# A change to a kernel

A Trainium2 kernel in raw Bass. Each change is traced through the code before it is run; then its result is given, and at the end why.

## The inputs

From the reference program:

~~~python
D_MODEL = 1024
BATCH = 1
SEQ = 256
DEPTH = 2
GRID_W = 64
CTX_LEN = 256
RET_HEADS = 4
RET_DK = 128
RET_DV = 256
RET_CHUNK = 128
RET_GAMMA_EXP0 = 5
NA_HEADS = 8
NA_DH = 64
NA_KH_MAX = 8
NA_KW = 16
FOU_GROUPS = 4
FOU_DG = 128
N_BRANCH = 3
D_FF = 2816
ROPE_BASE = 10000.0
LN_EPS = 1e-6
RET_QK_W = RET_HEADS * RET_DK
RET_V_W = RET_HEADS * RET_DV
NA_W = NA_HEADS * NA_DH
FOU_W = FOU_GROUPS * FOU_DG
SPLIT_SIZES = (RET_QK_W, RET_QK_W, RET_V_W, RET_V_W, NA_W, NA_W, NA_W, FOU_W, N_BRANCH * D_MODEL)
SPLIT_POINTS = tuple(sum(SPLIT_SIZES[:i + 1]) for i in range(len(SPLIT_SIZES) - 1))
D_IN = sum(SPLIT_SIZES)
DEEPNORM_ALPHA = (2 * DEPTH) ** 0.25
DEEPNORM_BETA = (8 * DEPTH) ** -0.25
kernel_name = 'hybrid_retention_natten_fnet_prefix_trunk'
~~~

The reference program's inputs, by name, type and shape:

~~~text
x: float32 [1, 256, 1024]
c: float32 [1, 1024]
ctx: float32 [1, 256, 1024]
c_ctx: float32 [1024]
ada_w: float32 [2, 1024, 9216]
ada_b: float32 [2, 9216]
ln_w: float32 [2, 3, 1024]
ln_b: float32 [2, 3, 1024]
ffa_w1: float32 [2, 1024, 2816]
ffa_w3: float32 [2, 1024, 2816]
ffa_w2: float32 [2, 2816, 1024]
mix_w_in: float32 [2, 1024, 8192]
ret_decay_logit: float32 [2, 2, 4]
ret_gn_w: float32 [2, 1024]
ret_gn_b: float32 [2, 1024]
ret_w_out: float32 [2, 1024, 1024]
na_rpb: float32 [2, 8, 15, 31]
na_w_out: float32 [2, 512, 1024]
fou_w_out: float32 [2, 512, 1024]
mix_w_o: float32 [2, 1024, 1024]
ffb_w1: float32 [2, 1024, 2816]
ffb_w3: float32 [2, 1024, 2816]
ffb_w2: float32 [2, 2816, 1024]
~~~

## The kernel

This version passes the check below. Parts that the changes do not touch are left out, as marked.

~~~python
import itertools
from contextlib import ExitStack
import concourse.bass as bass
from concourse import mybir
F32 = mybir.dt.float32
F32R = mybir.dt.float32r
ALU = mybir.AluOpType
ACT = mybir.ActivationFunctionType
AXX = mybir.AxisListType.X
P = 128
D = 1024
KD = D // P
SEQ = CTX = 256
TOK = SEQ + CTX
NT = TOK // P
LT = SEQ // P
DEPTH = 2
FF = 2816
KF = FF // P
GRID_W = 64
ROWS = SEQ // GRID_W
RH, DK, DV = 4, 128, 256
NH, DH = 8, 64
FG = 4
RPB_R, RPB_C = 15, 31
TAB = 128
EPS = 1e-6
ALPHA = float((2 * DEPTH) ** 0.25)
C_RQ, C_RK, C_RV, C_RG = 0, 512, 1024, 2048
C_NQ, C_NK, C_NV, C_FU, C_GT = 3072, 3584, 4096, 4608, 5120
RING = 4
TAIL = RING
UN = 1024
FFN_IT = KF // 2
SUBS = 3 * DEPTH
AR = 2
FFN_ADA = (2, 1, 1, 2, 1, 1, 0) * 3 + (0,)
N_FIRST = 2 * KD
N_FFN = FFN_IT * 4
def plan():
    at, u = {}, 0
    def put(name, n):
        nonlocal u
        at[name] = u
        u += n
    put("first", N_FIRST)
    for l in range(DEPTH):
        put(("w13", 3 * l), N_FFN)
        put(("w2", 3 * l), KF)
        put(("ret_in", l), 4 * 4)
        put(("rv", l), 8)
        put(("fu", l), 4)
        put(("na_in", l), 2 * 4)
        put(("nv", l), 4)
        put(("merge", l), 8 * 5)
        put(("wo", l), 8)
        put(("w13", 3 * l + 2), N_FFN)
        put(("w2", 3 * l + 2), KF)
    at["end"] = u
    return at
def trunk(nc, io, out):
    AT = plan()
    END = AT["end"]
    ctx = ExitStack()
    with ctx:
        def sem(name):
            return ctx.enter_context(nc.semaphore(name))
        def sb(name, shape, dt=F32, scope=ctx):
            return scope.enter_context(nc.sbuf_tensor(name, shape, dt))
        ps = ctx.enter_context(nc.psum_tensor("ps", [P, 8, 512], F32))
# ... lines 71 to 83 left out
        c2 = sb("c2", [P, 2, KD])
# ... lines 85 to 93 left out
        raw = sb("raw", [P, RING, UN])
# ... lines 95 to 102 left out
        def transition(scope):
            return (sb("lnw" + scope.tag, [P, D], scope=scope), sb("lnb" + scope.tag, [P, D], scope=scope),
                    sb("tA" + scope.tag, [P, 2, D], scope=scope), sb("tB" + scope.tag, [P, NT, D], scope=scope))
# ... lines 106 to 151 left out
        tab = nc.dram_tensor("rpb_table", [DEPTH, NH, RPB_R, TAB], F32).ap()
        loaded = [sem(f"loaded{i}") for i in range(RING)]
        w_rounded, w_split, unit_done = sem("w_rounded"), sem("w_split"), sem("unit_done")
        c_in, ident_in, const_in, pad_zero, pad_in, tab_in, dist_in, dft_in, adab_in = [
            sem(n) for n in ("c_in", "ident_in", "const_in", "pad_zero", "pad_in", "tab_in", "dist_in", "dft_in", "adab_in")]
        x_in, tables_set, c_sig, c_silu = [sem(n) for n in ("x_in", "tables_set", "c_sig", "c_silu")]
        lg_abs, lg_exp, lg_ready = sem("lg_abs"), sem("lg_exp"), sem("lg_ready")
        ada_loaded = [sem(f"ada_loaded{i}") for i in range(AR)]
        ada_step, adab_turned, adab_copied, adab_ready = [sem(n) for n in ("ada_step", "adab_turned", "adab_copied", "adab_ready")]
        gbias_in, first_mm, ada_mm, gate_ready, mods_ready = [sem(n) for n in ("gbias_in", "first_mm", "ada_mm", "gate_ready", "mods_ready")]
# ... lines 162 to 181 left out
        def tiles(i):
            return NT if i < SUBS - 2 else LT
        def htiles(i):
            return NT if i < SUBS - 1 else LT
        def post0(i):
            return sum(tiles(j) for j in range(i))
        def pre0(i):
            return sum(htiles(j) for j in range(i))
        def y0(i):
            return sum(tiles(j) - 1 for j in range(i))
        def width(i):
            return tiles(i) * P
        def mid(l):
            return TOK if l < DEPTH - 1 else SEQ
        ffns = [i for i in range(SUBS) if i % 3 != 1]
        def ff0(i):
            return KF * ffns.index(i)
        def stage0(i):
            return sum(KF if j % 3 != 1 else KD for j in range(i))
        IN_A = 28
        r_items = [[(h, s) for h in range(RH) for s in range(2 if l < DEPTH - 1 else 1)] for l in range(DEPTH)]
        n_items = [[(h, s, q) for h in range(NH) for s in range(2 if l < DEPTH - 1 else 1) for q in range(LT)]
                   for l in range(DEPTH)]
        f_items = [[(gr, s) for gr in range(FG) for s in range(2 if l < DEPTH - 1 else 1)] for l in range(DEPTH)]
        r0 = [0, len(r_items[0])]
        n0 = [0, len(n_items[0])]
        f0 = [0, len(f_items[0])]
        N_CONST = 10
        SCORE_BANKS = (0, 1, 6)
        def streams(i):
            return 2 if tiles(i) == NT else 1
        def early(l):
            return 2 // (len(r_items[l]) // RH)
        def key_n(item):
            return TOK if item[1] == 0 else CTX
        def chunks(i):
            return [(i, 2)] + ([(i + 1, 0), (i + 1, 1)] if i + 1 < SUBS else [])
        def ada0(i):
            return KD * sum(len(chunks(j)) for j in range(i))
        def gate_halves(i):
            return 2 * sum(streams(j) for j in range(i))
        def chunk_streams(s, w):
            return streams(s) if w == 2 else htiles(s) // LT
        def ada_sums(i):
            return gate_halves(i) + 2 * i
        MERGE_ADA = KD + 2
        ada_ops = list(itertools.accumulate((chunk_streams(s, w) for i in range(SUBS) for s, w in chunks(i) for _ in range(KD)),
                                            initial=0))
        def load_bias(queue, l, h):
            for r in range(ROWS):
                row = (l * NH + h) * RPB_R + 7 - r
                src = bass.AP(tab.tensor, offset=row * TAB, ap=[[1, GRID_W], [TAB, ROWS], [1, GRID_W]])
                part = (r % 2) * GRID_W
                queue.dma_start(bias[part:part + GRID_W, h % 2, r // 2, :].rearrange("p (r c) -> p r c", r=ROWS), src)\
                     .then_inc(bias_in[h % 2], 16)
        block = ctx.enter_context(nc.Block())
        @block.sync
        def _(sp):
            def unit(u, src):
                if u >= N_FIRST + RING:
                    sp.wait_ge(w_split, u - RING + 1)
                elif u >= RING:
                    sp.wait_ge(unit_done, u - RING + 1)
                s = u % RING
                k = src.shape[1]
                sp.dma_start(raw[:, s, :].rearrange("p (k n) -> p k n", k=k), src).then_inc(loaded[s], 16)
            def ada_load(i, n):
                s, w = chunks(i)[n // KD]
                kt, m = n % KD, ada0(i) + n
                if m >= AR:
                    sp.wait_ge(ada_step, ada_ops[m - AR + 1])
                sp.dma_start(araw[:, m % AR, :], io["ada_w"][s // 3, kt * P:(kt + 1) * P, bass.ds((s % 3 * 3 + w) * D, D)])\
                  .then_inc(ada_loaded[m % AR], 16)
            def gate_bias(i):
                if i:
                    sp.wait_ge(gate_ready, gate_halves(i))
                c = (i % 3 * 3 + 2) * D
                sp.dma_start(gbias[:], io["ada_b"][i // 3, c:c + D].partition_broadcast(P)).then_inc(gbias_in, 16)
            def rows(w, c0, n, k0=0, k1=KD):
                return w[k0 * P:k1 * P, bass.ds(c0, n)].rearrange("(k p) n -> p k n", p=P)
            sp.dma_start(c2[:, 0, :], io["c"].rearrange("a (k p) -> p (a k)", p=P), allow_slow_non_contiguous=True).then_inc(c_in, 16)
            sp.dma_start(c2[:, 1, :], io["c_ctx"].rearrange("(k p) -> p k", p=P), allow_slow_non_contiguous=True).then_inc(c_in, 16)
            for u in range(N_FIRST):
                unit(u, rows(io["ada_w"][0], u * P, P))
            def ln_params(i, T):
                lnw, lnb = T[0], T[1]
                if i % 3 == 1:
                    sp.wait_ge(unit_done, AT["wo", i // 3])
                elif i >= 1:
                    sp.wait_ge(ff_mul, 2 + ff0(i) + 1)
                sp.dma_start(lnw[:], io["ln_w"][i // 3, i % 3].partition_broadcast(P)).then_inc(ln_in, 16)
                sp.dma_start(lnb[:], io["ln_b"][i // 3, i % 3].partition_broadcast(P)).then_inc(ln_in, 16)
            def ffn(i):
                l, w = i // 3, "ffa" if i % 3 == 0 else "ffb"
                w1, w3, w2 = io[w + "_w1"][l], io[w + "_w3"][l], io[w + "_w2"][l]
                u = AT["w13", i]
                gate_bias(i)
                n_ada = KD * len(chunks(i))
                issued = 0
                for p in range(KF):
                    unit(u + 2 * p, rows(w1, p * P, P))
                    upto = min(n_ada, sum(FFN_ADA[:max(p - 4, 0)]) + AR)
                    for n in range(issued, upto):
                        ada_load(i, n)
                    issued = upto
                    unit(u + 2 * p + 1, rows(w3, p * P, P))
# ... lines 288 to 340 left out
            for t in range(LT):
                sp.wait_ge(x_ready, post0(SUBS - 1) + t + 1)
                sp.dma_start(out[0, t * P:(t + 1) * P, :], x[:, t, :]).then_inc(stored, 16)
            sp.wait_ge(stored, 16 * LT)
        @block.scalar
        def _(act):
            A = nc.scalar
            def rounded(u):
                if u >= END:
                    return
                s = u % RING
                act.wait_ge(loaded[s], 16 * (u // RING + 1))
                act.wait_ge(unit_done, u - RING + 1)
                A.activation(wh[:, s, :], raw[:, s, :], ACT.Copy).then_inc(w_rounded, 1)
            def norm(i, tB, u):
                def pre_scale(t):
                    act.wait_ge(pre_rstd, pre0(i) + t + 1)
                    A.activation(tB[:, t], x[:, t], ACT.Identity, scale=mv[:, 1, t, 2:3],
                                 bias=mv[:, 1, t, 3:4]).then_inc(pre_norm, 1)
                def modulate(t):
                    act.wait_ge(h_turned, pre0(i) + t + 1)
                    y = ps[:, 2 * t:2 * t + 2].rearrange("p a n -> p (a n)").rearrange("p (k n) -> p k n", k=KD)
                    s = t // LT
                    for k in range(KD):
                        ins = A.activation(tB[:, t, k * P:(k + 1) * P], y[:, k], ACT.Identity, scale=modT[:, i % 2, 1, k, s:s + 1],
                                           bias=modT[:, i % 2, 0, k, s:s + 1])
                    ins.then_inc(h_mod, 1)
                def round_h(t):
                    if t < NT - 1:
                        act.wait_ge(h_mod, (NT - 1) * i + t + 1)
                    else:
                        act.wait_ge(h_mod_last, i + 1)
                    A.activation(hh[:, :, t * P:(t + 1) * P], tB[:, t].rearrange("p (k n) -> p k n", k=KD),
                                 ACT.Copy).then_inc(h_hi, 1)
                n = htiles(i)
                if i == 0:
                    for t in range(n):
                        pre_scale(t)
                    for j in range(RING):
                        rounded(N_FIRST + j)
                else:
                    for t in range(LT):
                        pre_scale(t)
                        for j in range(2):
                            rounded(u + 2 * t + j)
                act.wait_ge(mods_ready, 2 * (i + 1))
                for t in range(LT):
                    modulate(t)
                    round_h(t)
                if i > 0:
                    for t in range(LT, n):
                        pre_scale(t)
                for t in range(LT, n):
                    if t < NT - 1:
                        modulate(t)
                    round_h(t)
            def form_b(i, u, src, n, ready, base, per):
                N = width(i)
                sh_ = (stage_m if i % 3 == 1 else stage_f)[0]
                for k0 in range(n):
                    if k0 >= TAIL:
                        rounded(u + RING + k0 - TAIL)
                    act.wait_ge(ready, base + per * (k0 + 1))
                    if k0 >= TAIL:
                        act.wait_ge(unit_done, u + k0 - TAIL + 1)
                    A.activation(sh_[:, k0 % TAIL, 0:N], src[:, k0, 0:N], ACT.Copy).then_inc(stage_hi, 1)
            def ffn(i):
                N = htiles(i) * P
                u, m = AT["w13", i], ff0(i)
                for p in range(KF):
                    v, j = u + 2 * p, p % 2
                    rounded(v + 4)
                    act.wait_ge(unit_done, v + 1)
                    act.wait_ge(ff_mul, m + p + 1)
                    A.activation(T_ffn[2][:, j, 0:N], ps[:, 2 * j, 0:N], ACT.Sigmoid).then_inc(ff_sig, 1)
                    rounded(v + 5)
                form_b(i, AT["w2", i], g, KF, ff_mul, 2 + m, 1)
            def decay(l, h):
                f, b = 2 * l * RH + h, (2 * l + 1) * RH + h
                act.wait_ge(dec_arg, RH * l + h + 1)
                if RH * l + h >= 1:
                    act.wait_ge(dec_ready, RH * l + h)
                A.activation(dec[:, h % 2, 0:2], dec[:, h % 2, 0:2], ACT.Exp)
                A.activation(dec2[:], dist[:, 2], ACT.Exp, scale=small[:, 5, f:f + 1])
                A.activation(dec[:, h % 2, 2:4], dist[:, 3], ACT.Exp, scale=small[:, 5, b:b + 1]).then_inc(dec_exp, 1)
            def retention(l):
                items, b = r_items[l], r0[l]
                per = len(items) // RH
                for h in range(1, early(l)):
                    decay(l, h)
                for t in range(len(items)):
                    act.wait_ge(r_out, b + t + 1)
                    if t >= 1:
                        act.wait_ge(r_var, b + t)
                    A.activation(rq2[:], ps[:, 4 + t % 3].rearrange("p (a n) -> p a n", a=2), ACT.Square).then_inc(r_sq, 1)
                    if t + 2 < len(items) and (t + 2) % per == 0 and (t + 2) // per >= early(l):
                        decay(l, (t + 2) // per)
# ... lines 438 to 461 left out
            def mixer(l):
                i, N = 3 * l + 1, mid(l)
                u = AT["ret_in", l]
                for j in range(16):
                    rounded(u + 4 + j)
                act.dma_start(dist[:], io["k_dist"]).then_inc(dist_in, 16)
                act.dma_start(dft_d[:], io["k_dft_d"]).then_inc(dft_in, 16)
                act.dma_start(dft_n[:], io["k_dft_n"]).then_inc(dft_in, 16)
                for p in range(4):
                    act.wait_ge(in_copied, 4 + IN_A * l + 2 * p + 2)
# ... lines 472 to 494 left out
                for t in range(NT):
                    act.wait_ge(*((nv_tile, (NT - 1) * l + t + 1) if t < NT - 1 else (unit_done, u + 4)))
                    A.copy(nv[:, t], ps[:, t]).then_inc(nv_copied, 1)
                attention(l, N)
# ... lines 499 to 501 left out
                def gate(v, mm, w):
                    act.wait_ge(unit_done, v + 2 * w + 1)
                    act.wait_ge(g_sum, 40 * l + 5 * mm + 2 * w + 1)
                    A.activation(sg[:, w, 0:N], ps[:, (0, 2, 5)[w], 0:N], ACT.Sigmoid).then_inc(g_sig, 1)
# ... lines 506 to 518 left out
            for t in range(LT):
                act.dma_start(x[:, t, :], io["x"][0, t * P:(t + 1) * P, :]).then_inc(x_in, 16)
                act.dma_start(x[:, LT + t, :], io["ctx"][0, t * P:(t + 1) * P, :]).then_inc(x_in, 16)
            act.wait_ge(c_in, 32)
            A.activation(c2s, c2[:], ACT.Sigmoid).then_inc(c_sig, 1)
            act.dma_start(ident[:], io["k_ident"]).then_inc(ident_in, 16)
            for l in range(DEPTH):
                act.dma_start(adarow[:, l, :], io["ada_b"][l].rearrange("(r c) -> r c", c=P)).then_inc(adab_in, 16)
            act.wait_ge(pad_zero, 1)
            for l in range(DEPTH):
                act.dma_start(pad[:, l, 48:48 + RPB_C], io["na_rpb"][l].rearrange("h r c -> (h r) c")).then_inc(pad_in, 16)
            norm(0, T_ffn[3], N_FIRST)
            for dst, name in ((flip, "k_flip"), (swap, "k_swap"), (ropeC, "k_rope_c"), (ropeS, "k_rope_s"), (wmask, "k_wmask")):
                act.dma_start(dst[:], io[name]).then_inc(const_in, 16)
            for l in range(DEPTH):
                act.dma_start(gnw[:, l, :], io["ret_gn_w"][l].rearrange("(k p) -> p k", p=P), allow_slow_non_contiguous=True).then_inc(const_in, 16)
                act.dma_start(gnb[:, l, :], io["ret_gn_b"][l].rearrange("(k p) -> p k", p=P), allow_slow_non_contiguous=True).then_inc(const_in, 16)
            act.dma_start(lgt[:], io["ret_decay_logit"].rearrange("l d h -> (l d h)").partition_broadcast(P)).then_inc(const_in, 16)
            act.wait_ge(pad_in, 16 * DEPTH)
            for l in range(DEPTH):
# ... lines 539 to 553 left out
        def _(pool):
            G = nc.gpsimd
            steps = [0]
            def link(ins):
                steps[0] += 1
                ins.then_inc(pool_step, 1)
                pool.wait_ge(pool_step, steps[0])
            def rstd(which, t, done):
                m = mv[:, which, t]
                link(G.tensor_scalar(m[:, 1:2], m[:, 1:2], EPS, None, ALU.add))
                ins = G.tensor_tensor(m[:, 2:3], m[:, 1:2], nhalf[:, 0:1], ALU.pow)
                if which == 0:
                    ins.then_inc(done, 1)
                    return
                link(ins)
                link(G.tensor_tensor(m[:, 3:4], m[:, 0:1], m[:, 2:3], ALU.mult))
                G.tensor_scalar(m[:, 3:4], m[:, 3:4], -1.0, None, ALU.mult).then_inc(done, 1)
            def norm(i, post, pre):
                npost, npre = tiles(i - 1) if post else 0, htiles(i) if pre else 0
                for t in range(max(npost, npre) + 1):
                    if t < npost:
                        pool.wait_ge(post_stat, post0(i - 1) + t + 1)
                        rstd(0, t, post_rstd)
                    if 1 <= t <= npre:
                        pool.wait_ge(pre_stat, pre0(i) + t)
                        rstd(1, t - 1, pre_rstd)
# ... lines 580 to 596 left out
        def _(dve):
            V = nc.vector
            steps = [0]
            def link(ins):
                steps[0] += 1
                ins.then_inc(dve_step, 1)
                dve.wait_ge(dve_step, steps[0])
            def f(ap):
                return ap.bitcast(F32)
            def split(u):
                if u >= END:
                    return
                dve.wait_ge(w_rounded, u + 1)
                s = u % RING
                V.tensor_tensor(wl[:, s, :], raw[:, s, :], f(wh[:, s, :]), ALU.subtract).then_inc(w_split, 1)
            def ada(i, n):
                s, w = chunks(i)[n // KD]
                kt, m = n % KD, ada0(i) + n
                dve.wait_ge(ada_loaded[m % AR], 16 * (m // AR + 1))
                for st in range(chunk_streams(s, w)):
                    c = c2[:, st, kt:kt + 1]
                    if kt == 0:
                        if m:
                            dve.wait_ge(ada_mm, ada_sums(i) + (0, gate_halves(i + 1) - gate_halves(i), gate_halves(i + 1) - gate_halves(i) + 1)[n // KD])
                        ins = V.tensor_scalar(acc[:, st], araw[:, m % AR], c, None, ALU.mult)
                    else:
                        dve.wait_ge(ada_step, ada_ops[m - 1] + st + 1)
                        ins = V.scalar_tensor_tensor(out=acc[:, st], in0=araw[:, m % AR], scalar=c, in1=acc[:, st], op0=ALU.mult, op1=ALU.add)
                    ins.then_inc(ada_step, 1)
            def take_gates(i, st, banks):
                dve.wait_ge(gbias_in, 16 * (i + 1))
                for h in range(2):
                    dve.wait_ge(ada_mm, ada_sums(i) + 2 * st + h + 1)
                    w = slice(h * 512, (h + 1) * 512)
                    V.scalar_tensor_tensor(out=gateB[:, st, w], in0=ps[:, banks[h], :], scalar=float(DV), in1=gbias[:, w], op0=ALU.mult,
                                           op1=ALU.add).then_inc(gate_ready, 1)
            def take_mods(s, w, bank, scale):
                ns = htiles(s) // LT
                c = s % 3 * 3 * KD + w * KD
                y = ps[:, bank, w * 2 * KD:(w + 1) * 2 * KD].rearrange("p (k s) -> p k s", k=KD)
                b = adaT[:, s // 3, c:c + KD].unsqueeze(2).broadcast_to([P, KD, ns])
                V.scalar_tensor_tensor(out=modT[:, s % 2, w, :, 0:ns], in0=y[:, :, 0:ns], scalar=scale, in1=b, op0=ALU.mult,
                                       op1=ALU.add).then_inc(mods_ready, 1)
            def next_mods(i, w, bank):
                dve.wait_ge(ada_mm, ada_sums(i + 1) - 1 + w)
                take_mods(i + 1, w, bank, float(DV))
            def norm(i, T, post, pre, y_done):
# ... lines 644 to 647 left out
                def stats(src, which, t, done):
                    for k in range(2):
                        ins = V.bn_stats(st[:, which, t % 2, 6 * k:6 * k + 6], src[:, k * 512:(k + 1) * 512])
                    link(ins)
                    V.bn_aggr(mv[:, which, t, 0:2], st[:, which, t % 2, 0:12]).then_inc(done, 1)
                def residual(t):
                    a = tA[:, t % 2]
                    if t < tiles(i - 1) - 1:
                        dve.wait_ge(y_tile, y0(i - 1) + t + 1)
                    else:
                        dve.wait_ge(unit_done, y_done)
                    dve.wait_ge(gate_ready, gate_halves(i))
                    link(V.scalar_tensor_tensor(out=a, in0=ps[:, 2 * t:2 * t + 2].rearrange("p a n -> p (a n)"),
                                                scalar=1.0 if (i - 1) % 3 == 1 else 0.5, in1=gateB[:, t // LT], op0=ALU.mult, op1=ALU.mult))
                    link(V.scalar_tensor_tensor(out=a, in0=x[:, t], scalar=ALPHA, in1=a, op0=ALU.mult, op1=ALU.add))
                    stats(a, 0, t, post_stat)
                def affine(t):
                    a = tA[:, t % 2]
                    dve.wait_ge(post_rstd, post0(i - 1) + t + 1)
                    link(V.scalar_tensor_tensor(out=a, in0=a, scalar=mv[:, 0, t, 0:1], in1=lnw[:], op0=ALU.subtract, op1=ALU.mult))
                    V.scalar_tensor_tensor(out=x[:, t], in0=a, scalar=mv[:, 0, t, 2:3], in1=lnb[:], op0=ALU.mult,
                                           op1=ALU.add).then_inc(x_ready, 1)
                    dve.wait_ge(x_ready, post0(i - 1) + t + 1)
                def rest(t):
                    dve.wait_ge(h_hi, pre0(i) + t + 1)
                    V.tensor_tensor(hl[:, :, t * P:(t + 1) * P], tB[:, t].rearrange("p (k n) -> p k n", k=KD),
                                    f(hh[:, :, t * P:(t + 1) * P]), ALU.subtract).then_inc(h_lo, 1)
                def modulate(t):
                    dve.wait_ge(h_turned, pre0(i) + t + 1)
                    dve.wait_ge(mods_ready, 2 * (i + 1))
                    y = ps[:, 2 * t:2 * t + 2].rearrange("p a n -> p (a n)").rearrange("p (k n) -> p k n", k=KD)
                    s = t // LT
                    for k in range(KD):
                        ins = V.tensor_scalar(tB[:, t, k * P:(k + 1) * P], y[:, k], modT[:, i % 2, 1, k, s:s + 1],
                                              modT[:, i % 2, 0, k, s:s + 1], ALU.mult, ALU.add)
                    ins.then_inc(h_mod_last, 1)
                def front(t):
                    if post:
                        affine(t)
                    if pre and t < npre:
                        stats(x[:, t], 1, t, pre_stat)
                if i == 0:
                    dve.wait_ge(x_in, 16 * NT)
                    for t in range(npre):
                        front(t)
                    dve.wait_ge(adab_turned, DEPTH)
                    V.tensor_copy(adaT[:].rearrange("p l r -> p (l r)"), ps[:, 6, 0:DEPTH * 72]).then_inc(adab_copied, 1)
                    dve.wait_ge(adab_copied, 1)
                    for l in range(DEPTH):
                        b = adaT[:, l].rearrange("p (s w k) -> p s w k", w=3, k=KD)[:, :, 1, :]
                        ins = V.tensor_scalar(b, b, 1.0, None, ALU.add)
                    link(ins)
                    for w in range(2):
                        dve.wait_ge(unit_done, (w + 1) * KD)
                        take_mods(0, w, 7 - 2 * w, 1.0)
                    for j in range(RING):
                        split(N_FIRST + j)
                    for t in range(LT):
                        rest(t)
                else:
                    u = y_done
                    residual(0)
                    residual(1)
                    front(0)
                    if npost > LT:
                        residual(2)
                    front(1)
                    if pre:
                        split(u)
                        split(u + 1)
                    if npost > LT:
                        residual(3)
                    if pre:
# ... lines 721 to 730 left out
            def form_b(i, u, src, n):
                N, b = width(i), stage0(i)
                sh_, sl_ = stage_m if i % 3 == 1 else stage_f
                for k0 in range(n):
                    if k0 >= TAIL:
                        split(u + RING + k0 - TAIL)
                    dve.wait_ge(stage_hi, b + k0 + 1)
                    V.tensor_tensor(sl_[:, k0 % TAIL, 0:N], src[:, k0, 0:N], f(sh_[:, k0 % TAIL, 0:N]), ALU.subtract).then_inc(stage_lo, 1)
            def ffn(i):
                N = htiles(i) * P
                u, m = AT["w13", i], ff0(i)
                n_ada, n = KD * len(chunks(i)), 0
                for p in range(KF):
# ... lines 744 to 749 left out
                    dve.wait_ge(ff_gate, m + p + 1)
                    dve.wait_ge(unit_done, v + 2)
                    V.tensor_tensor(g[:, p, 0:N], sgb, ps[:, 2 * j + 1, 0:N], ALU.mult).then_inc(ff_mul, 1)
                    if p == 7:
# ... lines 754 to 764 left out
            def rope(l, k):
                t = kq[:, k, 0:SEQ]
                dve.wait_ge(rope_mm, 8 * l + k + 1)
                V.tensor_tensor(rq2[:, k % 2], ps[:, 5 + k % 2, 0:SEQ], ropeS[:], ALU.mult)
                link(V.tensor_tensor(t, t, ropeC[:], ALU.mult))
                V.tensor_tensor(t, t, rq2[:, k % 2], ALU.add).then_inc(rope_done, 1)
            def dec_first(l, h):
                ff_, bb = 2 * l * RH + h, (2 * l + 1) * RH + h
                d = dec[:, h % 2, 0:2]
                link(V.tensor_scalar(d, dist[:, 0], small[:, 5, ff_:ff_ + 1], None, ALU.mult))
                V.scalar_tensor_tensor(out=d, in0=dist[:, 1], scalar=small[:, 5, bb:bb + 1], in1=d, op0=ALU.mult,
                                       op1=ALU.add).then_inc(dec_arg, 1)
            def decays(l):
                dve.wait_ge(dist_in, 16 * (l + 1))
                for h in range(early(l)):
                    dec_first(l, h)
# ... lines 781 to 796 left out
                def variance(t):
                    dve.wait_ge(r_var, b + t + 1)
                    V.tensor_scalar(rve[:, t % 2], ps[:, 7, SEQ:SEQ + LT], EPS, None, ALU.add).then_inc(r_vare, 1)
                def diagonal(t):
                    dve.wait_ge(r_rstd, b + t + 1)
                    for q in range(LT):
                        ins = V.tensor_scalar(rr[:, t % 2, q], ident[:], rve[:, t % 2, q:q + 1], float(DV), ALU.mult, ALU.mult)
                    ins.then_inc(r_diag, 1)
                def scale(t):
                    dve.wait_ge(r_spread, b + t + 1)
                    V.tensor_copy(rsp[:], ps[:, 7, 0:SEQ]).then_inc(r_taken, 1)
                    dve.wait_ge(r_taken, b + t + 1)
                    dve.wait_ge(r_sq, b + t + 1)
                    for a in range(2):
                        ins = V.tensor_tensor(ro[:, a], ps[:, 4 + t % 3, a * SEQ:(a + 1) * SEQ], rsp[:], ALU.mult)
                    ins.then_inc(r_used, 1)
                    dve.wait_ge(r_used, b + t + 1)
                def finish(t):
                    h, s = items[t]
                    for a in range(2):
                        k = 2 * h + a
                        ins = V.tensor_scalar(ro[:, a], ro[:, a], gnw[:, l, k:k + 1], gnb[:, l, k:k + 1], ALU.mult, ALU.add)
                    link(ins)
                    w = rgz[:, 2 * h:2 * h + 2, s * SEQ:(s + 1) * SEQ]
                    V.tensor_tensor(w, w, ro[:], ALU.mult).then_inc(r_fin, 1)
# ... lines 822 to 840 left out
                def invert(t):
                    dve.wait_ge(n_exp, b + t + 1)
                    if t >= 3:
                        dve.wait_ge(n_turn, b + t - 2)
                    link(V.reciprocal(nmax[:, t % 3, 3:4], nmax[:, t % 3, 2:3]))
                    V.tensor_scalar(jd[:, t % 3], flip[:] if items[t][1] == 0 else ident[:], nmax[:, t % 3, 3:4], None,
                                    ALU.mult).then_inc(n_jd, 1)
                def maximum(t):
                    h, s, q = items[t]
                    y = ps[:, SCORE_BANKS[t % 3]]
                    dve.wait_ge(n_score, b + t + 1)
                    if s == 0:
                        if q == 0:
                            dve.wait_ge(bias_masked, NH * l + h + 1)
                        link(V.tensor_tensor(y[:, 0:SEQ], y[:, 0:SEQ], bias[:, h % 2, q], ALU.add))
                    link(V.tensor_reduce(nmax[:, t % 3, 0:1], y[:, 0:key_n(items[t])], AXX, ALU.max))
                    V.tensor_scalar(nmax[:, t % 3, 1:2], nmax[:, t % 3, 0:1], -1.0, None, ALU.mult).then_inc(n_max, 1)
# ... lines 858 to 868 left out
            def copy_in(dst, u, idx):
                dve.wait_ge(unit_done, u + 1)
                V.tensor_copy(dst, ps[:, idx % 4, 0:dst.shape[-1]]).then_inc(in_copied, 1)
            def mixer(l):
# ... lines 873 to 891 left out
                for t in range(NT):
                    if t < NT - 1:
                        dve.wait_ge(rv_tile, (NT - 1) * l + t + 1)
                    else:
                        dve.wait_ge(unit_done, u + KD)
                    y = ps[:, 2 * t:2 * t + 2].rearrange("p a n -> p (a n)").rearrange("p (h n) -> p h n", h=RH)
                    m = vmean[:, t % 2]
                    link(V.tensor_reduce(m, y, AXX, ALU.add))
                    link(V.tensor_scalar(m, m, 1.0 / DV, None, ALU.mult))
                    V.tensor_tensor(rv[:, t].rearrange("p (h n) -> p h n", h=RH), y,
                                    m.unsqueeze(2).broadcast_to([P, RH, DV]), ALU.subtract).then_inc(rv_copied, 1)
                retention(l)
                for j in range(4):
# ... lines 905 to 922 left out
                for j in range(4):
                    split(u + 4 + j + 4)
                    dve.wait_ge(unit_done, u + 4 + j + 1)
                    d = nkq[:, 1, j]
                    ins = V.tensor_scalar(d[:, 0:SEQ].rearrange("p (r c) -> p r c", c=GRID_W)[:, :, ::-1],
# ... lines 928 to 943 left out
                for mm in range(KD):
                    v, q = u + 5 * mm, 5 + 40 * l + 5 * mm
                    z = rgz[:, mm, 0:N]
                    def gated(w, out, bank, uu):
                        dve.wait_ge(g_sig, 3 + 24 * l + 3 * mm + w + 1)
                        dve.wait_ge(unit_done, v + uu)
                        V.tensor_tensor(out, sg[:, w, 0:N], ps[:, bank, 0:N], ALU.mult).then_inc(g_sum, 1)
                    split(v + 4)
# ... lines 952 to 958 left out
                        gated(w, sg[:, w, 0:N], bank, 4)
                        dve.wait_ge(g_sum, q + 2 + 2 * n)
                        V.tensor_tensor(z, z, sg[:, w, 0:N], ALU.add).then_inc(g_sum, 1)
                        dve.wait_ge(g_sum, q + 3 + 2 * n)
                    if mm == 3:
                        next_mods(i, 0, 6)
                    if mm == 7:
                        next_mods(i, 1, 7)
                    else:
                        for n in range(2):
                            ada(i, MERGE_ADA + 2 * mm + n)
                form_b(i, AT["wo", l], rgz, KD)
            dve.sem_inc(ff_mul, 2)
            dve.sem_inc(in_copied, 4)
            dve.sem_inc(g_sum, 5)
            dve.sem_inc(w_split, N_FIRST)
            dve.wait_ge(c_sig, 1)
            V.tensor_tensor(c2[:], c2[:], c2s, ALU.mult).then_inc(c_silu, 1)
            norm(0, T_ffn, False, True, 0)
            dve.wait_ge(lg_exp, 1)
            link(V.tensor_scalar(small[:, 2], small[:, 1], 2.0, None, ALU.add))
            link(V.reciprocal(small[:, 3], small[:, 2]))
            link(V.tensor_tensor(small[:, 2], small[:, 1], small[:, 3], ALU.mult))
            link(V.tensor_tensor(small[:, 3], small[:, 2], small[:, 2], ALU.mult))
            link(V.tensor_scalar(small[:, 4], small[:, 3], 1.0 / 15, None, ALU.mult))
            for c in (13, 11, 9, 7, 5, 3):
                link(V.scalar_tensor_tensor(out=small[:, 4], in0=small[:, 4], scalar=1.0 / c, in1=small[:, 3],
                                            op0=ALU.add, op1=ALU.mult))
            link(V.tensor_scalar(small[:, 4], small[:, 4], 1.0, -2.0, ALU.add, ALU.mult))
            link(V.tensor_tensor(small[:, 4], small[:, 4], small[:, 2], ALU.mult))
            V.scalar_tensor_tensor(out=small[:, 5], in0=lgt[:], scalar=0.0, in1=small[:, 4], op0=ALU.min,
                                   op1=ALU.add).then_inc(lg_ready, 1)
            dve.wait_ge(lg_ready, 1)
            for l in range(DEPTH):
                ffn(3 * l)
                norm(3 * l + 1, T_ffn, True, True, AT["ret_in", l])
                mixer(l)
                norm(3 * l + 2, T_mix, True, True, AT["w13", 3 * l + 2])
                ffn(3 * l + 2)
                norm(3 * l + 3, T_ffn, True, 3 * l + 3 < SUBS, AT["w13", 3 * l + 3] if 3 * l + 3 < SUBS else END)
        @block.tensor
        def _(pe):
            T = nc.tensor
            def three(out, a, b, start, stop):
                T.matmul(out, a[0], b[0], start=start, stop=False)
                T.matmul(out, a[0], b[1], start=False, stop=False)
                return T.matmul(out, a[1], b[0], start=False, stop=stop)
            def ready(u):
                pe.wait_ge(w_split, u + 1)
            def form_a(u, bank, src, n, kts=KD, row=0, last=True, n0=0):
                s = u % RING
                if row == 0:
                    ready(u)
                for kt in range(kts):
                    c = (row + kt) * P
                    ins = three(ps[:, bank, n0:n], (wh[:, s, c:c + P], wl[:, s, c:c + P]),
                                (src[0][:, kt, n0:n], src[1][:, kt, n0:n]), kt == 0, kt == kts - 1)
                if last:
                    ins.then_inc(unit_done, 1)
            def first(u):
                s, w, k = u % RING, u // KD, u % KD
                pe.wait_ge(loaded[s], 16 * (u // RING + 1))
                c = 2 * (w * KD + k)
                for kt in range(KD):
                    ins = T.matmul(ps[:, 7 - 2 * w, c:c + 2], raw[:, s, kt * P:(kt + 1) * P], c2[:, :, kt], start=kt == 0, stop=kt == KD - 1)
                ins.then_inc(unit_done, 1)
            def ada_gates(i, st, banks):
                pe.wait_ge(ada_step, ada_ops[ada0(i) + KD])
                for h in range(2):
                    T.matmul(ps[:, banks[h], :], mean256[:], acc[:, st, h * 512:(h + 1) * 512], start=True, stop=True).then_inc(ada_mm, 1)
            def ada_mods(i, w, bank):
                pe.wait_ge(ada_step, ada_ops[ada0(i) + (w + 2) * KD])
                for k in range(KD):
                    for st in range(htiles(i + 1) // LT):
                        c = 2 * (w * KD + k) + st
                        ins = T.matmul(ps[:, bank, c:c + 1], acc[:, st, k * P:(k + 1) * P], mean256[:, 0:1], start=True, stop=True)
                ins.then_inc(ada_mm, 1)
            def turn(i, t):
                tB = (T_mix if i % 3 == 2 else T_ffn)[3]
                pe.wait_ge(pre_norm, pre0(i) + t + 1)
                for k in range(KD):
                    ins = T.transpose(ps[:, 2 * t + k // 4, (k % 4) * P:(k % 4 + 1) * P], tB[:, t, k * P:(k + 1) * P], ident[:])
                ins.then_inc(h_turned, 1)
            def begin(i, units):
                if i:
                    turn(i, 0)
                    turn(i, 1)
                pe.wait_ge(h_lo, pre0(i) + LT)
                if htiles(i) == LT:
                    for u, bank in units:
# ... lines 1049 to 1058 left out
            def form_b(i, u, n, made, count):
                b = stage0(i)
                sh_, sl_ = stage_m if i % 3 == 1 else stage_f
                def product(k0, t, first=False, last=False):
                    s = (u + k0) % RING
                    a = (sh_[:, k0 % TAIL, t * P:(t + 1) * P], sl_[:, k0 % TAIL, t * P:(t + 1) * P])
                    for h in range(2):
                        w = slice(h * 512, (h + 1) * 512)
                        ins = three(ps[:, 2 * t + h, :], a, (wh[:, s, w], wl[:, s, w]), first, last)
                    return ins
                def staged(k0):
                    pe.wait_ge(w_split, u + k0 + 1)
                    pe.wait_ge(stage_lo, b + k0 + 1)
                staged(0)
                late = (0, 1) if i % 3 != 1 else (2, 3)
                for t in [t for t in range(tiles(i)) if t not in late] + [t for t in range(tiles(i)) if t in late]:
                    if t == late[0]:
                        pe.wait_ge(made, count)
                    ins = product(0, t, first=True)
                ins.then_inc(unit_done, 1)
                for k0 in range(1, n - TAIL):
                    staged(k0)
                    for t in range(tiles(i)):
                        ins = product(k0, t)
                    ins.then_inc(unit_done, 1)
                for t in range(tiles(i)):
                    for k0 in range(n - TAIL, n):
# ... lines 1086 to 1088 left out
                        if t == tiles(i) - 1:
                            ins.then_inc(unit_done, 1)
                        elif k0 == n - 1:
                            ins.then_inc(y_tile, 1)
            def ffn(i):
# ... lines 1094 to 1096 left out
                for p in range(KF):
# ... lines 1098 to 1105 left out
                    if i + 1 < SUBS and p == 13:
                        pe.wait_ge(gate_ready, gate_halves(i + 1))
                        ada_mods(i, 0, 4)
                    if i + 1 < SUBS and p == 20:
                        ada_mods(i, 1, 5)
                pe.wait_ge(gate_ready, gate_halves(i + 1))
                if i + 1 < SUBS:
                    pe.wait_ge(mods_ready, 2 * (i + 2))
                form_b(i, AT["w2", i], KF, ff_mul, 2 + m + KF)
            def token_form(u, n, width_, tile_done, between={}):
                kt_per = UN // width_
                def product(k, t):
                    s = (u + k) % RING
                    for kk in range(kt_per):
                        kt = k * kt_per + kk
                        a = (hh[:, kt, t * P:(t + 1) * P], hl[:, kt, t * P:(t + 1) * P])
                        for h in range(width_ // 512):
                            w = slice(kk * 512 + h * 512, kk * 512 + (h + 1) * 512)
                            ins = three(ps[:, t * (width_ // 512) + h, :], a, (wh[:, s, w], wl[:, s, w]),
                                        kt == 0, kt == KD - 1)
                    return ins
                for k in range(n - TAIL):
                    ready(u + k)
                    for t in range(NT):
                        ins = product(k, t)
                    ins.then_inc(unit_done, 1)
                for t in range(NT):
                    for k in range(n - TAIL, n):
# ... lines 1134 to 1136 left out
                        if t == NT - 1:
                            ins.then_inc(unit_done, 1)
                        elif k == n - 1:
                            ins.then_inc(tile_done, 1)
# ... lines 1141 to 1144 left out
                def scores(t):
                    h, s = items[t]
                    if t >= 2:
                        pe.wait_ge(r_prob, b + t - 1)
                    for j, kt in enumerate(range(NT) if s == 0 else range(LT, NT)):
                        ins = T.matmul(ps[:, 2 * (t % 2) + j // 2, (j % 2) * SEQ:(j % 2 + 1) * SEQ],
                                       kq[:, h, kt * P:(kt + 1) * P], kq[:, 4 + h, s * SEQ:(s + 1) * SEQ],
                                       start=True, stop=True)
                    ins.then_inc(r_score, 1)
                def values(t):
                    h, s = items[t]
                    pe.wait_ge(r_prob, b + t + 1)
                    if t >= 3:
                        pe.wait_ge(r_used, b + t - 2)
                    kts = list(range(NT) if s == 0 else range(LT, NT))
                    for a in range(2):
                        for j, kt in enumerate(kts):
                            c = h * DV + a * P
                            ins = T.matmul(ps[:, 4 + t % 3, a * SEQ:(a + 1) * SEQ], rv[:, kt, c:c + P], rp[:, t % 2, j],
                                           start=j == 0, stop=j == len(kts) - 1)
                    ins.then_inc(r_out, 1)
                def variance(t):
                    pe.wait_ge(r_sq, b + t + 1)
                    if t >= 1:
                        pe.wait_ge(r_taken, b + t)
                    for q in range(LT):
                        for a in range(2):
                            ins = T.matmul(ps[:, 7, SEQ + q:SEQ + q + 1], rq2[:, a, q * P:(q + 1) * P], mean256[:, 0:1],
                                           start=a == 0, stop=a == 1)
                    ins.then_inc(r_var, 1)
                def spread(t):
                    pe.wait_ge(r_diag, b + t + 1)
                    T.matmul(ps[:, 7, 0:SEQ], mean256[:], rr[:, t % 2].rearrange("p q n -> p (q n)"), start=True, stop=True)\
                     .then_inc(r_spread, 1)
# ... lines 1179 to 1197 left out
                def scores(t):
                    h, s, q = items[t]
                    if t >= 3:
                        pe.wait_ge(n_exp, b + t - 2)
                    p0 = DH * (h % 2)
                    c = s * SEQ + q * P
                    T.matmul(ps[:, SCORE_BANKS[t % 3], 0:key_n(items[t])], nkq[p0:p0 + DH, 1, h // 2, c:c + P],
                             nkq[p0:p0 + DH, 0, h // 2, s * SEQ:TOK], start=True, stop=True).then_inc(n_score, 1)
                def turned(t):
                    pe.wait_ge(n_jd, b + t + 1)
                    if t >= 2:
                        pe.wait_ge(n_turnc, b + t - 1)
                    for j in range(key_n(items[t]) // P):
                        w = slice(j * P, (j + 1) * P)
                        ins = T.matmul(ps[:, 2 + t % 2, w], prob[:, t % 3, w], jd[:, t % 3], start=True, stop=True)
                    ins.then_inc(n_turn, 1)
                def values(t):
                    h, s, q = items[t]
                    pr = h // 2
                    pe.wait_ge(n_turnc, b + t + 1)
                    if t % (2 * per) == 0 and pr >= 2:
                        pe.wait_ge(n_lo, 4 * l + pr - 1)
                    p0, c = DH * (h % 2), s * SEQ + q * P
                    kts = list(range(NT) if s == 0 else range(LT, NT))
                    for j, kt in enumerate(kts):
                        ins = T.matmul(ps[p0:p0 + DH, 4 + pr % 2, c:c + P], nv[:, kt, h * DH:(h + 1) * DH],
                                       probT[:, t % 2, j * P:(j + 1) * P], start=j == 0, stop=j == len(kts) - 1)
                    ins.then_inc(n_out, 1)
# ... lines 1226 to 1232 left out
            def mixer(l):
                i, N, src = 3 * l + 1, mid(l), (hh, hl)
                c0 = IN_A * l + 1
                def inputs(u, idx, n, fresh=True):
                    for j in range(4):
                        if j or fresh:
                            pe.wait_ge(in_copied, c0 + idx + j)
                            form_a(u + j, j, src, n)
                        if KD < idx + j < 2 * KD:
                            rope(idx + j - KD - 1)
                def rope(k):
                    pe.wait_ge(in_copied, c0 + 3 + KD + k + 1)
                    if k >= 2:
                        pe.wait_ge(rope_done, 8 * l + k - 1)
                    T.matmul(ps[:, 5 + k % 2, 0:SEQ], swap[:], kq[:, k, 0:SEQ], start=True, stop=True).then_inc(rope_mm, 1)
# ... lines 1248 to 1295 left out
                pe.wait_ge(nv_copied, NT * (l + 1))
                pe.wait_ge(gate_ready, gate_halves(i + 1))
                attention(l)
                u = AT["merge", l]
# ... lines 1300 to 1315 left out
                        pe.wait_ge(n_lo, 4 * (l + 1))
                    form_a(v + 3, 3, (ah, al), N, kts=4, last=False)
                    form_a(v + 3, 4, (fh, fl), N, kts=4, row=4)
                    pe.wait_ge(g_sig, sgn + 3)
                    form_a(v + 4, 5, src, N)
                pe.wait_ge(mods_ready, 2 * (i + 2))
                form_b(i, AT["wo", l], KD, g_sum, 5 + 40 * (l + 1))
            pe.wait_ge(c_silu, 1)
            for u in range(RING):
                first(u)
            pe.wait_ge(ident_in, 16)
            pe.wait_ge(adab_in, 16 * DEPTH)
            for l in range(DEPTH):
                T.transpose(ps[:, 6, l * 72:(l + 1) * 72], adarow[:, l, :], ident[0:72, 0:72]).then_inc(adab_turned, 1)
            for u in range(RING, N_FIRST):
                first(u)
            turn(0, 0)
            turn(0, 1)
            pe.wait_ge(mods_ready, 2)
            pe.wait_ge(adab_copied, 1)
            turn(0, 2)
            turn(0, 3)
            for l in range(DEPTH):
                ffn(3 * l)
                mixer(l)
                ffn(3 * l + 2)
def constants():
    import numpy as np
    f32 = np.float32
    k = {"k_ident": np.eye(P, dtype=f32)}
    flip = np.zeros((P, P), f32)
    for r in range(P // GRID_W):
        for c in range(GRID_W):
            flip[r * GRID_W + GRID_W - 1 - c, r * GRID_W + c] = 1
    k["k_flip"] = flip
    swap = np.zeros((P, P), f32)
    C, S = np.zeros((P, SEQ), f32), np.zeros((P, SEQ), f32)
# ... lines 1353 to 1383 left out
_INS = ['x', 'c', 'ctx', 'c_ctx', 'ada_w', 'ada_b', 'ln_w', 'ln_b', 'ffa_w1', 'ffa_w3', 'ffa_w2', 'mix_w_in',
        'ret_decay_logit', 'ret_gn_w', 'ret_gn_b', 'ret_w_out', 'na_rpb', 'mix_w_o',
        'ffb_w1', 'ffb_w3', 'ffb_w2']
def kernel(**inputs):
# ... lines 1388 to 1391 left out
    arrays, io = {}, {}
    both = [("na_fou_w_out", np.concatenate([inputs["na_w_out"], inputs["fou_w_out"]], axis=1))]
    for name, a in [(n, inputs[n]) for n in _INS] + both + list(constants().items()):
        a = np.ascontiguousarray(a)
        arrays[f"in_{name}"] = a
        io[name] = nc.dram_tensor(f"in_{name}", a.shape, mybir.dt.from_np(a.dtype), kind="ExternalInput").ap()
    out = nc.dram_tensor("out_0", (1, SEQ, D), F32, kind="ExternalOutput").ap()
# ... lines 1399 to 1402 left out
~~~

## The check

Each version is built for the chip and then run in the instruction-level simulator with its race detector on. The run must end, and the outputs must be finite and agree with the reference within bounds. A version can fail by a data race, a semaphore race, a deadlock, NaN or inf, wrong values, a read of memory that it has not written, or a refusal by the build. The simulator fills memory that was never written with NaN and refuses most reads of bytes that still belong to an earlier tile.

## Change 1, to the kernel above

~~~diff
--- before.py
+++ after.py
@@ -35,7 +35,7 @@
 SUBS = 3 * DEPTH
 AR = 2
 FFN_ADA = (2, 1, 1, 2, 1, 1, 0) * 3 + (0,)
-N_FIRST = 2 * KD
+N_FIRST = KD
 N_FFN = FFN_IT * 4
 def plan():
     at, u = {}, 0
@@ -215,17 +215,19 @@
         def key_n(item):
             return TOK if item[1] == 0 else CTX
         def chunks(i):
+            if i < 0:
+                return [(0, 0)]
             return [(i, 2)] + ([(i + 1, 0), (i + 1, 1)] if i + 1 < SUBS else [])
         def ada0(i):
-            return KD * sum(len(chunks(j)) for j in range(i))
+            return KD * sum(len(chunks(j)) for j in range(-1, i))
         def gate_halves(i):
             return 2 * sum(streams(j) for j in range(i))
         def chunk_streams(s, w):
             return streams(s) if w == 2 else htiles(s) // LT
         def ada_sums(i):
-            return gate_halves(i) + 2 * i
+            return 1 + gate_halves(i) + 2 * i
         MERGE_ADA = KD + 2
-        ada_ops = list(itertools.accumulate((chunk_streams(s, w) for i in range(SUBS) for s, w in chunks(i) for _ in range(KD)),
+        ada_ops = list(itertools.accumulate((chunk_streams(s, w) for i in range(-1, SUBS) for s, w in chunks(i) for _ in range(KD)),
                                             initial=0))
         def load_bias(queue, l, h):
             for r in range(ROWS):
@@ -262,7 +264,8 @@
             sp.dma_start(c2[:, 0, :], io["c"].rearrange("a (k p) -> p (a k)", p=P), allow_slow_non_contiguous=True).then_inc(c_in, 16)
             sp.dma_start(c2[:, 1, :], io["c_ctx"].rearrange("(k p) -> p k", p=P), allow_slow_non_contiguous=True).then_inc(c_in, 16)
             for u in range(N_FIRST):
-                unit(u, rows(io["ada_w"][0], u * P, P))
+                ada_load(-1, u)
+                unit(u, rows(io["ada_w"][0], D + u * P, P))
             def ln_params(i, T):
                 lnw, lnb = T[0], T[1]
                 if i % 3 == 1:
@@ -687,9 +690,13 @@
                     if pre and t < npre:
                         stats(x[:, t], 1, t, pre_stat)
                 if i == 0:
+                    ada(-1, 0)
                     dve.wait_ge(x_in, 16 * NT)
                     for t in range(npre):
                         front(t)
+                        ada(-1, 1 + t)
+                    for n in range(1 + npre, KD):
+                        ada(-1, n)
                     dve.wait_ge(adab_turned, DEPTH)
                     V.tensor_copy(adaT[:].rearrange("p l r -> p (l r)"), ps[:, 6, 0:DEPTH * 72]).then_inc(adab_copied, 1)
                     dve.wait_ge(adab_copied, 1)
@@ -697,9 +704,10 @@
                         b = adaT[:, l].rearrange("p (s w k) -> p s w k", w=3, k=KD)[:, :, 1, :]
                         ins = V.tensor_scalar(b, b, 1.0, None, ALU.add)
                     link(ins)
-                    for w in range(2):
-                        dve.wait_ge(unit_done, (w + 1) * KD)
-                        take_mods(0, w, 7 - 2 * w, 1.0)
+                    dve.wait_ge(unit_done, N_FIRST)
+                    take_mods(0, 1, 5, 1.0)
+                    dve.wait_ge(ada_mm, 1)
+                    take_mods(0, 0, 7, float(DV))
                     for j in range(RING):
                         split(N_FIRST + j)
                     for t in range(LT):
@@ -974,6 +982,7 @@
             dve.sem_inc(w_split, N_FIRST)
             dve.wait_ge(c_sig, 1)
             V.tensor_tensor(c2[:], c2[:], c2s, ALU.mult).then_inc(c_silu, 1)
+            dve.wait_ge(c_silu, 1)
             norm(0, T_ffn, False, True, 0)
             dve.wait_ge(lg_exp, 1)
             link(V.tensor_scalar(small[:, 2], small[:, 1], 2.0, None, ALU.add))
@@ -1016,11 +1025,11 @@
                 if last:
                     ins.then_inc(unit_done, 1)
             def first(u):
-                s, w, k = u % RING, u // KD, u % KD
+                s = u % RING
                 pe.wait_ge(loaded[s], 16 * (u // RING + 1))
-                c = 2 * (w * KD + k)
+                c = 2 * (KD + u)
                 for kt in range(KD):
-                    ins = T.matmul(ps[:, 7 - 2 * w, c:c + 2], raw[:, s, kt * P:(kt + 1) * P], c2[:, :, kt], start=kt == 0, stop=kt == KD - 1)
+                    ins = T.matmul(ps[:, 5, c:c + 2], raw[:, s, kt * P:(kt + 1) * P], c2[:, :, kt], start=kt == 0, stop=kt == KD - 1)
                 ins.then_inc(unit_done, 1)
             def ada_gates(i, st, banks):
                 pe.wait_ge(ada_step, ada_ops[ada0(i) + KD])
@@ -1331,6 +1340,7 @@
                 first(u)
             turn(0, 0)
             turn(0, 1)
+            ada_mods(-1, 0, 7)
             pe.wait_ge(mods_ready, 2)
             pe.wait_ge(adab_copied, 1)
             turn(0, 2)
~~~

### Trace

1. The diff, in order.
- `N_FIRST` goes from 16 to 8, which moves every unit number and slot (`u % RING`).
- `chunks(-1)` is `[(0, 0)]`. `ada0` and `ada_ops` now begin at -1, and `ada_sums` gains 1.
- SP: `ada_load(-1, u)` goes ahead of each first unit, touching `araw` and `ada_loaded`. The unit source moves to columns `D + u * P`.
- DVE `norm(0)`: eight `ada(-1, n)` calls, touching `acc` and `ada_step`. `take_mods(0, 1, 5)` comes after `unit_done`, and `take_mods(0, 0, 7)` after `ada_mm >= 1`.
- DVE start: a wait on `c_silu`.
- PE `first`: bank 5, columns `2 * (KD + u)`.
- PE: `ada_mods(-1, 0, 7)` after `turn(0, 1)`.

2. Unit ring with N_FIRST = 8. Units 0..3 load freely. Units 4..7 wait `unit_done >= 1..4`, and units 8..11 (`u < 12`) wait 5..8. Unit 12 wants `w_split >= 9`. DVE's `dve.sem_inc(w_split, N_FIRST)` gives 8 and `split(8)` gives 9, so slot 0 is reloaded only after its reader. `rounded(8)` waits `loaded[0] >= 48`, the third load of slot 0 (units 0, 4, 8). The ring is consistent.

3. Values. The old code took chunk w = 0 from columns 0..1023 and w = 1 from 1024..2047. Now `first` reads columns D..2D-1 and writes bank 5 columns 16..31. `take_mods(0, 1, 5)` reads `w * 2 * KD` = 16 to 32, the same columns. For w = 0, `ada_load(-1, n)` has s = 0, w = 0 and column `(0 * 3 + 0) * D` = 0, which is the shift. `mean256` (a mean over 256, as its other uses with `float(DV)` suggest) is multiplied back by `float(DV)`. The arithmetic agrees.

4. `araw` slots. `ada0(-1)` sums an empty range, so m = n.
- n = 0 and 1: no wait.
- n = 2: SP waits `ada_step >= ada_ops[1]`. `chunk_streams(0, 0)` is `htiles(0) // LT` = 4 // 2 = 2, so the value is 2, both reads of slot 0.
- n = 7: it waits `ada_ops[6]` = 12.
- First load of the next group, m = 8: it waits `ada_ops[7]` = 14, and m = 9 waits 16.

DVE waits `ada_loaded[0] >= 16` for m = 0 and `ada_loaded[1] >= 64` for m = 7. Each slot has one DMA in flight at a time, so no count can be filled by another transfer.

5. DVE `ada(-1, n)`. At n = 0, `if m:` is false, so there is no wait on `ada_mm`, and nobody has read `acc` yet. At n = 1 the waits are `ada_ops[0] + 1` = 1 and then 2, which order the read of `acc[:, st]` after its write. The operand `c2` is written on the same engine, and the Trainium skill's VectorE page says a same-engine read-after-write needs a semaphore. The added `dve.wait_ge(c_silu, 1)` supplies it. The loop runs n = 0, then 1..4 beside the four fronts, then 5..7. Sixteen increments are made in all, so `ada_step` stands at 16.

6. Can SP starve DVE during this? SP stops at units 4..7 on `unit_done`. PE's `first(0..3)` needs only `c_silu` and loads, and `first(4..7)` further needs `ident_in` and `adab_in`, from DMAs that ACT issues before its `norm`. None of these needs the new `ada` work, so all eight chunks arrive.

7. PSUM banks. `first` writes bank 5 while DVE may copy bank 6 into `adaT`. `take_mods(0, 1, 5)` follows `unit_done >= 8`. `turn(0, 0)` and `turn(0, 1)` write banks 0..3, and `turn(0, 2)` touches banks 4 and 5 only after `mods_ready >= 2`. Bank 7 is written only by `ada_mods(-1, 0, 7)`. No pair collides.

8. PE `ada_mods(-1, 0, 7)`: which count does it wait for? The line is `pe.wait_ge(ada_step, ada_ops[ada0(i) + (w + 2) * KD])`. With i = -1 and w = 0 the index is 0 + 2 * 8 = 16. The `+ 2` suits ordinary i, whose chunk list starts with `(i, 2)`, so that w = 0 ends after two chunks. `chunks(-1)` has one chunk, ending at index 8. The first 16 entries are eight of `chunk_streams(0, 0)` = 2 and eight of `chunk_streams(0, 2)` = `streams(0)` = 2, so `ada_ops[16]` = 32. PE waits for 32.

9. Can `ada_step` reach 32 before DVE needs PE? It holds 16 after step 5. The next sixteen increments belong to `ada(0, 0..7)`, which run in DVE's `ffn(0)`, after `norm(0)`. Inside `norm(0)` stands `dve.wait_ge(ada_mm, 1)`, and the first `ada_mm` increment comes from that same `ada_mods(-1, 0, 7)`. `ada_gates` for sublayer 0 lies in PE's `ffn(0)`, later in program order. Even `ada(0, 0)` itself has m = 8 and kt = 0, so it waits `ada_mm >= ada_sums(0) + 0` = 1. The printed increments of `ada_step` are only the `then_inc` in `ada`. So PE waits for DVE at 32 and DVE waits for PE at `ada_mm` 1.

10. The rest. `mean256` is now read by PE earlier than before. Its writer is not printed, so its order against this read is not judged. The place of `c2s` and `araw` in memory is also in left-out lines. `ada_sums(i)` with its extra 1 matches the one new increment, and `next_mods` gets `ada_sums(i + 1) - 1 + w`, which equals the old value plus 1. These counts would be consistent, but PE never passes the wait.

11. Weighing. The cycle of steps 8 and 9 depends on no timing: every schedule stops with `ada_step` at 16. The unseen placements in step 10 are only possible faults. The forecast is a deadlock between PE and DVE at the start of the kernel, before any output is stored.

Verdict before the run: it deadlocks (chance of passing: 3 in 100).

### Result

The version deadlocked.

~~~text
DeadlockException: Deadlock detected!
simulate(): machine quiescent with 59 timeline(s) still parked — deadlock:
  core 0 I-1346: parked on SemWait { wait: SyncWait { sync_type: semaphore, id: 133, ant_name: Some("mods_ready"), wait_mode: sem_ge_imm, wait_value: Some(2), wait_reg: None }, receive_overhead_ns: 4 }
  core 0 I-4101: parked on SemWait { wait: SyncWait { sync_type: semaphore, id: 136, ant_name: Some("post_stat"), wait_mode: sem_ge_imm, wait_value: Some(1), wait_reg: None }, receive_overhead_ns: 35 }
  core 0 I-4453: parked on SemWait { wait: SyncWait { sync_type: semaphore, id: 131, ant_name: Some("ada_mm"), wait_mode: sem_ge_imm, wait_value: Some(1), wait_reg: None }, receive_overhead_ns: 7 }
[cut]
~~~

## Trying a fix

Steps 8 and 9 found this fault: the message, cut after three entries, shows DVE's `ada_mm` wait for 1 unmet, with `mods_ready` below 2. The offset in `ada_mods` must be one chunk for i = -1, so PE waits `ada_ops[8]` = 16; ordinary sublayers keep two.

~~~diff
--- before.py
+++ after.py
@@ -1037,5 +1037,5 @@
                     T.matmul(ps[:, banks[h], :], mean256[:], acc[:, st, h * 512:(h + 1) * 512], start=True, stop=True).then_inc(ada_mm, 1)
             def ada_mods(i, w, bank):
-                pe.wait_ge(ada_step, ada_ops[ada0(i) + (w + 2) * KD])
+                pe.wait_ge(ada_step, ada_ops[ada0(i) + (w + (2 if i >= 0 else 1)) * KD])
                 for k in range(KD):
                     for st in range(htiles(i + 1) // LT):
~~~

The eight `ada(-1, n)` calls bring `ada_step` to 16 before DVE waits on `ada_mm`, so PE passes and the cycle opens. The next `ada_step` increment follows `ada_mm >= 1`, so `acc` is not overwritten early. All later indices stay as they were. The main risk is the unprinted writer of `mean256`, whose order against the earlier read is unseen; `turn(0, 0)` likely follows it through Pool's statistics. A pass is likely. Chance of passing: 85 in 100.

The patched version passed the check.

The run confirms that PE's wait for 16 opens the cycle; the patched version was not run on a chip. The patch cures the fault and gives up neither an overlap nor any part of the change. Passing the chunk offset from each `ada_mods` call would serve too. The forecast's order for `mean256`, "likely follows it through Pool's statistics", is a guess at left-out lines; the pass does not prove that route.

## Why change 1 failed

The deciding rule comes from the code: a wait must not ask for more than can be incremented before the waiting engine is itself needed. Before the change `ada_mods` served only i >= 0, whose chunk list begins with `(i, 2)`, so `w + 2` counted right. A chip would hang as well (not run); the Trainium skill's page on debugging hangs names unsatisfiable semaphore waits as a cause.

The trace in hindsight. The forecast was right; steps 8 and 9 decided it, and 32 against 16 recounts.

Step 1 is false in "moves every unit number and slot (`u % RING`)". The first units keep numbers 0 to 7, and later units move down by 8, a multiple of `RING` = 4, so they keep their slots; only their load counts per slot fall by two.

Step 6 is false: "None of these needs the new `ada` work". SP issues `unit(2)` behind `ada_load(-1, 2)`, which waits `ada_step >= 2`, and `unit(7)` behind one that waits 12. The loads do need it. The later `ada` calls in turn need PE through SP's order: `ada_load(-1, 5)` stands behind `unit(4)`, which waits `unit_done >= 1`. All eight chunks still arrive, because each of these waits asks only for an earlier unit or chunk.

Step 7 is false: "Bank 7 is written only by `ada_mods(-1, 0, 7)`". `turn(0, 3)` writes banks 6 and 7, after `mods_ready >= 2`.

Step 10 left the writer of `mean256` and the placement of `c2s` and `araw` to unseen lines. The patched version has the same accesses, so the simulator accepts them; for the chip that settles nothing.

To carry over. When a helper that turns a chunk index into a semaphore count is called for a new group with a different chunk list, recompute its wait value for that call and compare it with the increments the other engine can make before it next needs the waiting engine.
